# A change to a kernel

A Trainium2 kernel in raw Bass. Each change is traced through the code before it is run; then its result is given, and at the end why.

## The inputs

From the reference program:

~~~python
D_MODEL = 1024
BATCH = 1
SEQ = 1024
DEPTH = 2
DEC_BATCH = 8
DEC_SEQ = 8
PAST_LEN = 512
PAGE_SIZE = 128
N_A_LAYERS = DEPTH // 2
N_B_LAYERS = DEPTH - N_A_LAYERS
D_RNN = (D_MODEL * 5) // 4
RG_BLOCKS = 16
RG_BLOCK_W = D_RNN // RG_BLOCKS
RG_CONV_W = 4
RG_C = 8.0
N_HEADS = 16
HEAD_DIM = 64
Q_BLOCK = 128
D_FF = 3 * D_MODEL
FFN_CONV_W = 3
EPS = 1e-6
kernel_name = 'yoco_rglru_fox_convffn_step'
~~~

The reference program's inputs, by name, type and shape:

~~~text
x_prompt: float32 [1, 1024, 1024]
x_sample: float32 [8, 8, 1024]
c_prompt: float32 [1, 1024]
c_sample: float32 [8, 1024]
cache_k: float32 [40, 128, 16, 64]
cache_v: float32 [40, 128, 16, 64]
cache_logf: float32 [40, 128, 16]
page_table: int32 [8, 4]
state_rglru_conv: float32 [1, 8, 3, 1280]
state_rglru_h: float32 [1, 8, 1280]
state_ffn_conv: float32 [2, 8, 2, 6144]
mod_w: float32 [2, 1024, 6144]
mod_b: float32 [2, 6144]
norm_mix_g: float32 [2, 1024]
norm_ffn_g: float32 [2, 1024]
rg_w_in: float32 [1, 1024, 2560]
rg_conv_w: float32 [1, 4, 1280]
rg_conv_b: float32 [1, 1280]
rg_wa: float32 [1, 16, 80, 80]
rg_ba: float32 [1, 1280]
rg_wx: float32 [1, 16, 80, 80]
rg_bx: float32 [1, 1280]
rg_lambda: float32 [1, 1280]
rg_w_out: float32 [1, 1280, 1024]
kv_norm_g: float32 [1024]
kv_mod_w: float32 [1024, 2048]
kv_mod_b: float32 [2048]
kv_w: float32 [1024, 2064]
kv_b_f: float32 [16]
fa_wq: float32 [1, 1024, 1024]
fa_wo: float32 [1, 1024, 1024]
ffn_w_up: float32 [2, 1024, 6144]
ffn_conv_w: float32 [2, 3, 6144]
ffn_conv_b: float32 [2, 6144]
ffn_w_down: float32 [2, 3072, 1024]
final_norm_g: float32 [1024]
~~~

## The kernel

This version passes the check below. Parts that the changes do not touch are left out, as marked.

~~~python
from contextlib import ExitStack, contextmanager
import concourse.bass as bass
from concourse import mybir
ALU = mybir.AluOpType
ACT = mybir.ActivationFunctionType
F32 = mybir.dt.float32
F32R = mybir.dt.float32r
BF16 = mybir.dt.bfloat16
AX_X = mybir.AxisListType.X
P = 128
D = 1024
KT = D // P
SEQ = 1024
NB, TD = 8, 8
TS = NB * TD
PAD = 2
S0 = SEQ + PAD
T = S0 + TS
PC = S0 // 3
NV = 1 + NB
D_RNN = 1280
RT = D_RNN // P
RH = RT // 2
# ... lines 24 to 27 left out
NH, HD = 16, 64
PAGE, NPG = 128, 4
PAST = PAGE * NPG
EPS = 1e-6
NEG = -1e30
LOGS = HD + 4
RING = 4
# ... lines 35 to 44 left out
UNIT = KT * P
STRIP = 256
# ... lines 47 to 50 left out
MT = 2 * 6 * KT + 2 * KT
def mod_at(layer, chunk):
    return (layer * 6 + chunk) * KT
KV_SH, KV_SC = 2 * 6 * KT, 2 * 6 * KT + KT
NORMS = [(mod_at(0, SH1), mod_at(0, SC1)), (mod_at(0, SH2), mod_at(0, SC2)), (KV_SH, KV_SC),
# ... lines 56 to 59 left out
    _b0, _b1 = (P * _j) // RG_W, (P * _j + P - 1) // RG_W
    GATE_IN.append(list(range(RG_W * _b0 // P, (RG_W * (_b1 + 1) - 1) // P + 1)))
def bursts(unit):
    return 0 if unit % RT < 2 else BURST
# ... lines 64 to 75 stand in the diff
        self.sem, self.n, self.loop = sem, n, 0
    def next(self, k=1):
        self.n += k
        return self.n + self.loop
    def now(self):
        return self.n + self.loop
@contextmanager
def rounds(eng, trips, per):
    before = [(c, c.n, c.loop) for c in per]
# ... lines 85 to 91 left out
def trunk(nc, I, O):
# ... lines 93 to 110 left out
    TB = T * 4
    O_X, O_HN, O_R3, O_W, O_C = 0, KT * TB, 3 * KT * TB, 3 * KT * TB + 65408, 3 * KT * TB + 65408 + 6 * UNIT * 4
    X = at("X", O_X, [P, KT, T])
    HH = at("HH", O_HN, [P, KT, T], F32R)
    HL = at("HL", O_HN + KT * TB, [P, KT, T], F32R)
    w = Area(O_W, O_C)
    WRAW = w("WRAW", [P, 2, UNIT])
    WH = w("WH", [P, 2, UNIT], F32R)
    WL = w("WL", [P, 2, UNIT], F32R)
    c = Area(O_C, 212832)
    MOD = c("MOD", [P, MT, NV])
# ... lines 122 to 124 left out
    RS = c("RS", [P, T])
    ID = c("ID", [P, P])
    ONES = c("ONES", [P, P])
# ... lines 128 to 131 left out
    SPT = c("SPT", [P, 4, RT])
    H0 = c("H0", [P, RT, NB])
    KVB = c("KVB", [NH, 1])
# ... lines 135 to 140 stand in the diff
    RI = c("RI", [P, 4])
    CQ_OFF = c.off
    CQ = c("CQ", [P, KT, NH])
# ... lines 144 to 152 left out
    CUM_OFF = c.off
    CUM = c("CUM", [NH, SEQ])
    TNS = at("TNS", CUM_OFF, [P, KT, TS])
    CUMM = at("CUMM", CUM_OFF, [P, PAST + TS])
    CUMS = at("CUMS", RS_OFF, [P, PAST + TS])
    MKS = at("MKS", RS_OFF + 4 * (PAST + TS), [P, NB, TS])
# ... lines 159 to 166 stand in the diff
    ACC = n_("ACC", [P, T])
    MU = [at(f"MU{n}", O_R3 + (16384 + 4096 * n if n < 4 else 48000 + 4096 * (n - 4)), [P, 2, 512]) for n in range(8)]
    CTP = at("CTP", CUM_OFF + 2048, [P, KT, 32])
    MROW = at("MROW", CUM_OFF + 3072, [P, STRIP])
# ... lines 171 to 179 left out
    GW = r("GW", [P, 2, 2, 3, P])
# ... lines 181 to 187 left out
    YH = at("YH", O_HN, [P, RT, T], F32R)
    YL = at("YL", O_HN + RT * TB, [P, RT, T], F32R)
# ... lines 190 to 205 left out
    STG = kv("STG", [P, 2, T])
# ... lines 207 to 222 left out
    PT = a("PT", [P, 2, RING, 512])
# ... lines 224 to 227 left out
    VS = [b(f"VS_{e}", [P, KT, P]) for e in range(2)]
# ... lines 229 to 238 left out
    VB = [a(f"VB{n}", [P, NPG, D]) for n in range(2)]
    OS = a("OS", [P, 2 * P])
# ... lines 241 to 243 left out
    EAK = [w2(f"EAK{e}", [P, P]) for e in range(2)]
    EAP = w2("EAP", [P, P])
    KN = w2("KN", [P, KT, TS])
    VST = w2("VST", [P, KT, TS])
# ... lines 248 to 250 left out
    VB.append(b("VB2", [P, NPG, D]))
    VN = b("VN", [TS, D])
    SS = [b(f"SS{e}", [P, KEYS]) for e in range(2)]
    PTS = at("PTS", CUM_OFF, [P, NPG + 1, P])
    LFP = CUMM[:, 0:PAST]
    OH = at("OH", O_HN, [P, KT, T], F32R)
    OL = at("OL", O_R3, [P, KT, T], F32R)
# ... lines 258 to 260 left out
    XSC = nc.dram_tensor("x_kept", [P, KT, T], F32, kind="Internal").ap()
    NCS = nc.dram_tensor("logs", [NH, 2, SEQ], F32, kind="Internal").ap()
    PS = ctx.enter_context(nc.psum_tensor("PS", [P, 8 * 512], F32))
# ... lines 264 to 270 stand in the diff
        const_rows kq_in0 kq_in1 kq_in2 kq_in3 x_kept x_again v_in0 v_in1 s_ready max_done exp_done inv_done p_normed turned0 turned1 pt_act pt_dve weighed
        o_taken o_split0 os_ready cq_psum cq_done
        lfp_in lfn_in kb_in0 kb_in1 kb_in2 vb_in0 vb_in1 vb_in2 kn_in vst_in vn_psum vn_ready qx_ready cumm_ready
        sc_psum sc_nm sc_exp sc_ri sc_ptp sc_pt sc_o sc_os sc_back os_hi sconst o_ready y_out""".split()
    S = {n: ctx.enter_context(nc.semaphore(n)) for n in names}
    def bc_t(ap):
        return ap.unsqueeze(2).broadcast_to([ap.shape[0], NB, TD])
# ... lines 278 to 285 left out
    def prompt(slot, rows=P):
        return three(PS[0:rows, SLOT[slot]:SLOT[slot] + 1536])[:, :, 0:PC]
    def sample(slot, rows=P):
        o = SLOT[slot] + 1024 + PC
# ... lines 290 to 292 left out
    def _(sp):
        def weights(first, units, peel):
# ... lines 295 to 299 left out
            with sp.Fori(k, units // 2) as i:
# ... lines 301 to 313 left out
        def slices(unit):
            done = sum(bursts(n) for n in range(unit))
            for x in range(done, done + bursts(unit)):
# ... lines 317 to 319 left out
                elif i == 0:
                    sp.wait_ge(S["pair_free"] if x else S["dve_lo"], 2 + RH if x else KT + 1)
# ... lines 322 to 326 left out
        sp.dma_start(X[:], I["xT"].rearrange("k p t -> p k t")).then_inc(S["x_in"], 16)
# ... lines 328 to 429 left out
        sp.dma_start(X[:], XSC).then_inc(S["x_again"], 16)
        weights(UNITS_1 + 2, UNITS_2 - 2, False)
    @block.gpsimd
    def _(pool):
        pool.memset(ZERO[:], 0.0).then_inc(S["filled"], 1)
        pool.memset(ONES[:], 1.0).then_inc(S["filled"], 1)
        pool.memset(TINY[:], 1e-30).then_inc(S["filled"], 1)
        pool.wait_ge(S["filled"], 3)
        raw, hi = [Count(S["w_raw0"]), Count(S["w_raw1"])], Count(S["pool_hi"])
        used = {"A": Count(S["used_act"]), "D": Count(S["used_dve"]), "P": Count(S["used_pe"])}
        def split(u, who):
# ... lines 441 to 443 left out
            pool.tensor_tensor(WH[:, u, :], WRAW[:, u, :], ZERO[:].broadcast_to([P, UNIT]),
                               ALU.add).then_inc(hi.sem, 1)
            pool.wait_ge(hi.sem, hi.next())
            pool.tensor_tensor(WL[:, u, :], WRAW[:, u, :], WH[:, u, :].bitcast(F32),
                               ALU.subtract).then_inc(S["split_done"], 1)
# ... lines 449 to 455 left out
        def attention():
            for g in range(GROUPS):
                for a, qt in enumerate(TILE_QT[g % 2]):
                    for e in range(2):
# ... lines 460 to 462 left out
                        L = (qt + 1) * P
                        pool.tensor_tensor(tile[:, o:o + L], tile[:, o:o + L],
                                           RIN[:, t % 16:t % 16 + 1].broadcast_to([P, L]), ALU.mult)\
                            .then_inc(S["p_normed"], 1)
            for p in range(KT):
                pool.wait_ge(S["o_split0"], p + 1)
                pool.tensor_tensor(OL[:, p, 0:S0], OF[:, p, 0:S0], OH[:, p, 0:S0].bitcast(F32), ALU.subtract)\
                    .then_inc(S["o_ready"], 1)
        for item in order:
# ... lines 472 to 475 left out
            with rounds(pool, n, {raw[0]: 8 * len(whos), raw[1]: 8 * len(whos), hi: len(whos)}
                        | {used[w_]: whos.count(w_) for w_ in set(whos)}):
                for u, who in enumerate(whos):
                    split(u % 2, who)
    @block.tensor
    def _(pe):
        split = Count(S["split_done"])
# ... lines 483 to 489 stand in the diff
        def job(slot, wh, wl, xh, xl, kts, first=True, last=True, fresh=None):
            for n, k in enumerate(kts):
                if fresh:
                    pe.wait_ge(fresh.sem, fresh.next())
                for m, (lhs, rhs) in enumerate(((wh, xh), (wh, xl), (wl, xh))):
                    for c, (lo, hi) in enumerate(PIECES):
                        o = SLOT[slot] + 512 * c
                        mm = pe.matmul(PS[:, o:o + hi - lo], lhs(n), rhs[:, k, lo:hi],
                                       start=first and n == 0 and m == 0,
                                       stop=last and n == len(kts) - 1 and m == 2)
            return mm
        def unit_job(u, xh, xl, fresh=None):
# ... lines 502 to 524 stand in the diff
                unit_job(1, xh, xl)
                pairs -= 1
            with rounds(pe, pairs, {split: 2, free[0]: 1, free[1]: 1}):
                for u in range(2):
                    unit_job(u, xh, xl)
        def norm():
# ... lines 531 to 553 stand in the diff
            pe.wait_ge(sem, landed)
            if k == 0 and c > 1:
                pe.wait_ge(S["mods_tile"], c - 1)
            for j in range(4):
                mm = pe.matmul(PS[32 * j:32 * j + 32, o:o + STRIP], CTP[:, k, :],
                               buf[:, j // 2, j % 2 * STRIP:j % 2 * STRIP + STRIP], start=k == 0, stop=k == KT - 1,
                               skip_group_check=True)
            mm.then_inc(S["mods_used"], 1)
        def mod_turn(c):
            o = 3072 + 512 * (c % 2) + STRIP
            pe.wait_ge(S["mods_row"], c + 1)
            for h in range(2):
                mm = pe.transpose(PS[:, o + P * h:o + P * (h + 1)], MROW[:, P * h:P * (h + 1)], ID[:])
            mm.then_inc(S["mods_turned"], 1)
# ... lines 568 to 582 left out
        gate_w, xc = [Count(S["gate_w0"]), Count(S["gate_w1"])], Count(S["xc_ready"])
        for half in range(2):
            if half == 0:
                two_units()
# ... lines 587 to 592 left out
            for j in range(RH):
# ... lines 594 to 597 left out
                for u in range(2):
                    pe.wait_ge(free[u].sem, free[u].next())
                    for n, k in enumerate(kk):
                        for c, (lo, hi) in enumerate(PIECES):
                            mm = pe.matmul(PS[:, SLOT[u] + 512 * c:SLOT[u] + 512 * c + hi - lo], GW[:, (RH * half + j) % 2, u, n, :],
                                           XC[:, k, lo:hi], start=(n == 0), stop=(n == len(kk) - 1))
                    mm.then_inc(ready[u], 1)
        y = Count(S["y_ready"])
        def out_pair(fresh=None):
            for s in range(2):
                pe.wait_ge(free[s].sem, free[s].next())
                for u in range(2):
                    pe.wait_ge(split.sem, split.next())
                    mm = job(s, tiles(WH, u), tiles(WL, u), YH, YL, range(5 * u, 5 * u + 5), u == 0, u == 1,
                             fresh if s == 0 else None)
                    if u == 1:
                        mm.then_inc(ready[s], 1)
# ... lines 615 to 619 left out
        def ffn():
            def up(pairs):
                proj(HH, HL, pairs)
            def down():
                chunks = act_chunk.next(GC)
                with rounds(pe, 2, {split: 2, free[0]: 2, free[1]: 2}):
                    pe.wait_ge(act_chunk.sem, chunks)
                    for u in range(2):
                        pe.wait_ge(split.sem, split.next())
                        for s in range(2):
                            pe.wait_ge(free[s].sem, free[s].next())
# ... lines 631 to 633 left out
            def last_down():
                chunks = act_chunk.next(GC)
                for v in range(4):
# ... lines 637 to 640 left out
                    for part in (range(GC - 1), range(GC - 1, GC)):
                        for s in range(2):
                            if part[0] == 0:
                                pe.wait_ge(free[s].sem, free[s].next())
# ... lines 645 to 647 left out
                            mm = job(s, lambda n: WH[:, u, at_ + n * P:at_ + (n + 1) * P],
                                     lambda n: WL[:, u, at_ + n * P:at_ + (n + 1) * P], AH, AL, part,
                                     first=part[0] == 0, last=part[0] > 0)
                            if part[0]:
                                mm.then_inc(ready[s], 1)
            two_units()
            up(GC - 1)
            with rounds(pe, NG - 1, {split: 12, free[0]: 8, free[1]: 8, act_chunk: GC}):
                for u in range(2):
                    unit_job(u, HH, HL)
# ... lines 658 to 663 left out
        two_units()
        pe.wait_ge(split.sem, split.next())
        pe.wait_ge(free[0].sem, free[0].next())
        job(0, tiles(WH, 0), tiles(WL, 0), HH, HL, range(KT)).then_inc(ready[0], 1)
        split.next()
        proj(HH, HL, KT // 2 - 1)
        v_staged, v_kept = Count(S["v_staged"]), Count(S["v_kept"], -1)
        def turn_values(u, first=False):
# ... lines 672 to 675 left out
            for k in range(KT):
                mm = pe.transpose(PS[:, 3072 + k * P:3072 + (k + 1) * P], STG[:, u, k * P:(k + 1) * P], ID[:])
            mm.then_inc(S["v_turned"], 1)
        unit_job(0, HH, HL)
        unit_job(1, HH, HL)
        turn_values(0, first=True)
        with rounds(pe, KT // 2 - 1, {split: 2, free[0]: 1, free[1]: 1, v_staged: 2, v_kept: 2}):
            unit_job(0, HH, HL)
            turn_values(1)
# ... lines 685 to 691 stand in the diff
            o, L, q = 1024 * e, (qt + 1) * P, slice(qt * P, qt * P + P)
            if g % 2 == 0 and a == 0:
                pe.wait_ge(S[f"kq_in{n}"], 128 * (p // 2 + 1))
            if t > 1:
                pe.wait_ge(S["exp_done"], t - 1)
            for lo in range(0, L, 512):
                hi = min(L, lo + 512)
                pe.matmul(PS[:, o + lo:o + hi], Q1[n][:, q], K1[n][:, lo:hi], start=True, stop=False)
                pe.matmul(PS[:, o + lo:o + hi], Q2[n][0:LOGS, q], K2[n][0:LOGS, lo:hi], start=False, stop=True)
            pe.matmul(PS[:, o + L - P:o + L], IDB[:], MSKB[:], start=False, stop=True, skip_group_check=True)\
              .then_inc(S["s_ready"], 1)
        def turn_weights(g, i, e):
# ... lines 704 to 709 left out
            for n, qt in enumerate(BLOCKS[g % 2]):
                if qt >= kt:
                    tile, w_ = weights_of(g, qt, e)
                    mm = pe.transpose(PS[:, o + n * P:o + (n + 1) * P], tile[:, w_ + kt * P:w_ + (kt + 1) * P], ID[:])
            mm.then_inc(S[f"turned{e}"], 1)
        def weigh(g, i):
            st, p, kt, lo = STEP0[g] + i, g // 2, key_tile(g, i), first_column(g, i)
# ... lines 717 to 723 left out
            cuts = (lo, 512) if lo > 256 else (lo, (lo + 512) // 2, 512)
            for c, end in zip(cuts, cuts[1:]):
                for e in range(2):
                    rows = slice(HD * e, HD * e + HD)
                    mm = pe.matmul(PS[rows, o + c:o + end], VS[p % 2][:, kt, rows], PT[:, e, st % RING, c:end],
                                   start=(i == 0 and c == lo), stop=True, skip_group_check=True)
            mm.then_inc(S["weighed"], 1)
        def keys_by_queries(k):
# ... lines 732 to 745 left out
            for c, end in ((0, 256), (256, KEYS)):
                for j in range(4):
                    rows = slice(32 * j, 32 * j + 32)
                    mm = pe.matmul(PS[rows, o + c:o + end], EAK[e][:, rows], CUMS[:, c:end], start=False, stop=True,
                                   skip_group_check=True)
            mm.then_inc(S["sc_psum"], 1)
        def turn_request(k):
# ... lines 753 to 755 left out
            pe.transpose(PS[0:TS, 2560:2560 + P], SS[k % 2][:, PAST:KEYS], ID[:]).then_inc(S["sc_ptp"], 1)
        def heads(v, j):
            return v.rearrange("p (f j c) -> p j f c", f=2, j=4)[:, j]
        def weigh_request(k):
            pe.wait_ge(S["sc_pt"], k + 1)
            pe.wait_ge(S[f"vb_in{k % 3}"], 64 * (k // 3 + 1))
            for g in range(NPG + 1):
                for j in range(4):
                    rows = slice(32 * j, 32 * j + 32)
                    if g < NPG:
                        mm = pe.matmul(PS[rows, 3072:3328], PTS[:, g, rows], heads(VB[k % 3][:, g, :], j), start=(g == 0),
                                       stop=False, skip_group_check=True)
                    else:
                        mm = pe.matmul(PS[rows, 3072:3328], PTS[0:TS, g, rows], heads(VN[:], j), start=False, stop=True,
                                       skip_group_check=True)
            mm.then_inc(S["sc_o"], 1)
        def turn_back(k):
# ... lines 773 to 775 left out
            for f in range(2):
                mm = pe.transpose(PS[:, 3584 + f * P:3584 + (f + 1) * P], OS[:, f * P:(f + 1) * P], ID[:])
            mm.then_inc(S["sc_back"], 1)
        for u in range(2):
            pe.wait_ge(free[u].sem, free[u].now() + 1)
# ... lines 781 to 805 left out
        for k in range(KT):
            mm = pe.transpose(PS[0:TS, 2048 + k * P:2048 + (k + 1) * P], VST[:, k, :], ID[:])
        mm.then_inc(S["vn_psum"], 1)
# ... lines 809 to 828 left out
    def _(act):
        ready, free = [Count(S["ready0"]), Count(S["ready1"])], [S["free0"], S["free1"]]
        sq_free, x_done, var, tn = Count(S["dve_acc"]), Count(S["x_done"]), Count(S["dve_var"]), Count(S["dve_tn"])
        spread = Count(S["rs_psum"])
        me = Count(S["act_self"])
        for n in range(2):
            act.sem_inc(S[f"kv_out{n}"], 16)
            act.sem_inc(S[f"split_out{n}"], 64)
            act.sem_inc(S[f"v_out{n}"], 16)
        def chain(ins):
            ins.then_inc(me.sem, 1)
            act.wait_ge(me.sem, me.next())
        def got(s):
            act.wait_ge(ready[s].sem, ready[s].next())
            act.sem_inc(S["used_act"], 1)
        def squares(made=None):
            with rounds(act, KT // 2, {sq_free: 2} | ({made: 2} if made else {})) as i:
                for u in range(2):
                    if made:
                        act.wait_ge(made.sem, made.next())
                    act.wait_ge(sq_free.sem, sq_free.next())
# ... lines 850 to 871 stand in the diff
            high(n)
        act.wait_ge(S["consts"], 16 * N_CONSTS)
        act.wait_ge(S["filled"], 3)
# ... lines 875 to 882 left out
        conv_free, pair_free, tanh_ = Count(S["conv_free"]), Count(S["pair_free"]), Count(S["act_tanh"])
        for jt in range(2):
            act.dma_start(GW[:, jt], I["rg_gate_w"][jt]).then_inc(S[f"gate_w{jt}"], 16)
        for half in range(2):
            if half:
                act.wait_ge(S["pair_free"], 2 + RH - 1)
            with rounds(act, RH, {ready[0]: 1, ready[1]: 1, conv_free: 1}) as j:
                got(0)
                act.wait_ge(conv_free.sem, conv_free.next())
                act.activation(three(RU[:, 3:3 + S0]), prompt(0), ACT.Copy)
                ru = RU[:, 3 + S0:WU].rearrange("p (b t) -> p b t", b=NB)
                act.activation(ru[:, :, 0:3], RHALO[:, j + RH * half, :].rearrange("p (b t) -> p b t", b=NB), ACT.Copy)
                act.activation(ru[:, :, 3:3 + TD], req(sample(0)), ACT.Copy).then_inc(free[0], 1)
                got(1)
                act.activation(three(YG[:, j + RH * half, 0:S0]), prompt(1), ACT.Gelu_apprx_tanh)
                act.activation(YG[:, j + RH * half, S0:T], sample(1), ACT.Gelu_apprx_tanh).then_inc(free[1], 1)
            for j in range(RH):
# ... lines 900 to 904 left out
                act.activation(rs[:, S0:T], sample(0), ACT.Sigmoid, bias=RGP[:, jt, 5:6]).then_inc(free[0], 1)
                act.wait_ge(ready[1].sem, ready[1].next())
                act.activation(three(ri[:, 0:S0]), prompt(1), ACT.Sigmoid, bias=RGP[:, jt, 6:7])
                act.activation(ri[:, S0:T], sample(1), ACT.Sigmoid, bias=RGP[:, jt, 6:7]).then_inc(free[1], 1)
                if jt + 2 < RT:
                    act.dma_start(GW[:, jt % 2], I["rg_gate_w"][jt + 2]).then_inc(S[f"gate_w{jt % 2}"], 16)
                act.wait_ge(free[0], ready[0].now() + 1)
                act.wait_ge(free[1], ready[1].now() + 1)
# ... lines 913 to 916 left out
                act.activation(rq, rs, ACT.Sqrt, bias=TINY[:]).then_inc(S["act_sqrt"], 1)
                if half:
                    act.activation(YH[:, j, :], YG[:, j, :], ACT.Copy).then_inc(S["y_hi"], 1)
# ... lines 920 to 922 left out
        with act.Fori(RH, RT) as k:
            act.activation(YH[:, k, :], YG[:, k, :], ACT.Copy).then_inc(S["y_hi"], 1)
        act.wait_ge(S["rst_out"], 32)
        act.dma_start(X[:], I["xT"].rearrange("k p t -> p k t")).then_inc(S["x_back"], 16)
# ... lines 927 to 931 left out
        def ffn(layer):
            def chunk(n, c):
                act.wait_ge(act_rdy.sem, act_rdy.next())
                for s in range(2):
# ... lines 936 to 942 left out
                    act.activation(FC[:, s, S0:T], sample(s), ACT.Identity, **par).then_inc(free[s], 1)
# ... lines 944 to 946 left out
                act.activation(AH[:, c, :], FC[:, 0, :], ACT.Copy).then_inc(S["f_hi"], 1)
# ... lines 948 to 974 left out
        def staged(s, where):
            act.wait_ge(out[s].sem, out[s].next(16))
            act.activation(three(STG[:, s, 0:S0]), prompt(s), ACT.Copy)
            act.activation(STG[:, s, S0:T], sample(s), ACT.Copy).then_inc(me.sem, 1)
            act.wait_ge(me.sem, me.next())
            act.dma_start(where, STG[:, s, :]).then_inc(out[s].sem, 16)
        def halves_out(s, to, i):
            act.wait_ge(free[s], ready[s].now() + 1)
# ... lines 983 to 1012 left out
        def values_split(u, pair):
            act.wait_ge(v_turned.sem, v_turned.next())
            act.wait_ge(vout[u].sem, vout[u].next(16))
            act.activation(VSP[:, u].rearrange("p k c -> p (k c)"), PS[:, 3072:4096], ACT.Copy).then_inc(v_kept.sem, 1)
# ... lines 1017 to 1019 left out
        def value_unit(s, j):
            got(s)
            staged(s, O["kv"][j + KT])
            act.sem_inc(free[s], 1)
            act.sem_inc(S["v_staged"], 1)
# ... lines 1025 to 1039 left out
        act.wait_ge(S["dve_lo"], 4 * KT + 1)
        act.dma_start(XSC, X[:]).then_inc(S["x_kept"], 16)
        with rounds(act, KT // 2, {ready[0]: 1, ready[1]: 1} | {o: 64 for o in parts}) as i:
            for s in range(2):
# ... lines 1044 to 1048 left out
                act.activation(QS[:, i * 2 + s, :], sample(s), ACT.Copy, scale=float(HD) ** -0.5).then_inc(S["k_hi"], 2)
                halves_out(s, QSC, i)
        act.drain().then_inc(S["q_ready"], 2)
        def weights_turned(g, i):
            st, lo = STEP0[g] + i, first_column(g, i)
# ... lines 1054 to 1056 left out
            act.activation(PT[:, 0, st % RING, lo:512], PS[:, 2048 + lo:2560], ACT.Copy).then_inc(S["pt_act"], 1)
        def exps(g, a, e):
            qt, t = TILE_QT[g % 2][a], 8 * g + 2 * a + e
            tile, o = weights_of(g, qt, e)
            L = (qt + 1) * P
# ... lines 1062 to 1066 left out
        def output(g):
# ... lines 1068 to 1071 left out
            for n in range(2):
                at_ = BLOCKS[g % 2][2 * n]
                ins = act.activation(blocks[:, at_:at_ + 2, :],
                                     PS[:, o + 256 * n:o + 256 * n + 256].rearrange("p (a x) -> p a x", a=2), ACT.Copy)
            ins.then_inc(S["o_taken"], 1)
# ... lines 1077 to 1087 left out
        def output_hi(k):
            act.activation(OH[:, k, 0:S0], OF[:, k, 0:S0], ACT.Copy).then_inc(S["o_split0"], 1)
# ... lines 1090 to 1094 left out
        def turned_request(k):
            act.wait_ge(S["sc_ptp"], k + 1)
            act.activation(PTS[:, 0:NPG, :].rearrange("p g q -> p (g q)"), PS[:, 2048:2048 + PAST], ACT.Copy)
            act.activation(PTS[0:TS, NPG, :], PS[0:TS, 2560:2560 + P], ACT.Copy).then_inc(S["sc_pt"], 1)
        def weighed_request(k):
            act.wait_ge(S["sc_ri"], k + 1)
            act.wait_ge(S["sc_o"], k + 1)
            act.activation(OS[:], PS[:, 3072:3328], ACT.Copy, scale=RI[:, k % 2:k % 2 + 1]).then_inc(S["sc_os"], 1)
        def heads_back(k):
            act.wait_ge(S["sc_back"], k + 1)
            for f in range(2):
                for e in range(2):
                    dst, src = own_heads(OH, k, f, e)
                    ins = act.activation(dst, src, ACT.Copy)
            ins.then_inc(S["os_hi"], 1)
        exps_request(0)
        act.wait_ge(S["vn_psum"], 1)
        act.activation(VN[:], PS[0:TS, 2048:2048 + D], ACT.Copy).then_inc(S["vn_ready"], 1)
# ... lines 1113 to 1124 left out
        for s in range(2):
            ready[s].next(KT // 2)
        act.wait_ge(S["os_ready"], NB)
# ... lines 1128 to 1133 stand in the diff
        act.wait_ge(S["y_out"], 16 * KT)
    @block.vector
# ... lines 1136 to 1142 stand in the diff
        def chain(ins):
            ins.then_inc(me.sem, 1)
            dve.wait_ge(me.sem, me.next())
        def got(s):
            dve.wait_ge(ready[s].sem, ready[s].next())
        def add_square(u):
            dve.wait_ge(sq.sem, sq.next())
            TT(ACC[:], ACC[:], SQ[:, u, :], ALU.add).then_inc(accs.sem, 1)
            dve.wait_ge(accs.sem, accs.next())
        def rms():
            got(0)
# ... lines 1154 to 1172 stand in the diff
        def scaled_samples(n):
            sh, sc = NORMS[n]
            chain(TT(TNS[:], X[:, :, S0:T], RS[:, S0:T].unsqueeze(1).broadcast_to([P, KT, TS]), ALU.mult))
            t = TNS[:].rearrange("p k (b t) -> p k b t", b=NB)
            by, plus = (MOD[:, c:c + KT, 1:NV].unsqueeze(3).broadcast_to([P, KT, NB, TD]) for c in (sc, sh))
            chain(TT(t, t, by, ALU.mult))
            TT(t, t, plus, ALU.add).then_inc(S["dve_tns"], 1)
# ... lines 1180 to 1196 stand in the diff
                    dve.wait_ge(los.sem, los.now())
                    scaled(n, k + 2)
        def residual(s, k, gate, per_unit=1):
            got(s)
            if s == 1 or per_unit == 1:
                dve.sem_inc(S["used_dve"], 1)
            TT(req(XS[:, s, :]), req(sample(s)), bc_t(MOD[:, gate + k, 1:NV]), ALU.mult)\
              .then_inc(me.sem, 1)
            STT(three(X[:, k, 0:S0]), prompt(s), MOD[:, gate + k, 0:1], three(X[:, k, 0:S0]),
                ALU.mult, ALU.add).then_inc(free[s], 1)
            dve.wait_ge(me.sem, me.next())
            TT(X[:, k, S0:T], X[:, k, S0:T], XS[:, s, :], ALU.add).then_inc(S["x_done"], 1)
        var = Count(S["dve_var"])
        dve.sem_inc(S["dve_acc"], 2)
        dve.sem_inc(S["dve_lo"], 1)
        dve.sem_inc(S["conv_free"], 1)
        dve.sem_inc(S["pair_free"], 2)
        dve.sem_inc(S["act_ready"], 1)
        dve.wait_ge(S["consts"], 16 * N_CONSTS)
        chain(dve.memset(CTP[:], 0.0))
        chain(dve.tensor_copy(IDB[:], ID[:]))
        chain(dve.tensor_copy(MSKB[:], CQ[:].rearrange("p q h -> p (q h)")))
        dve.wait_ge(S["sigmoid"], 1)
        TT(CTP[:, :, 0:NV], CT[:], SG[:], ALU.mult).then_inc(S["silu"], 1)
# ... lines 1221 to 1223 left out
        chain(TSC(z, e, 2.0, None, ALU.add))
        chain(dve.reciprocal(z, z))
        chain(TT(z, z, e, ALU.mult))
        chain(TT(z2, z, z, ALU.mult))
# ... lines 1228 to 1235 left out
        TSC(SPT[:, 1, :], SP4[:], -2.0, None, ALU.mult).then_inc(S["sp_done"], 1)
        dve.sem_inc(free[0], 1)
# ... lines 1238 to 1257 left out
        dve.sem_inc(free[1], 1)
# ... lines 1259 to 1269 left out
        def all_mods():
# ... lines 1271 to 1273 left out
            for layer in range(2):
                for chunk in (G1, G2):
                    m = mod_at(layer, chunk)
                    ins = TSC(MOD[:, m:m + KT, :], MOD[:, m:m + KT, :], 1.0, None, ALU.add)
            ins.then_inc(S["mods_done"], 1)
        dve.wait_ge(S["dve_lo"], KT + 1)
# ... lines 1280 to 1282 left out
        for half in range(2):
            if half:
                dve.wait_ge(ready[1].sem, ready[1].now())
            for j in range(RH):
# ... lines 1287 to 1289 left out
                dve.wait_ge(free[0], ready[0].now() + 1)
                ru = RU[:, 3 + S0:WU].rearrange("p (b t) -> p b t", b=NB)
                xp, xs = XC[:, j, 0:S0], req(XC[:, j, S0:T])
                TSC(xp, RU[:, 0:S0], RGP[:, jt, 0:1], RGP[:, jt, 4:5], ALU.mult, ALU.add).then_inc(me.sem, 1)
                TSC(xs, ru[:, :, 0:TD], RGP[:, jt, 0:1], RGP[:, jt, 4:5], ALU.mult, ALU.add).then_inc(me.sem, 1)
                me.next(2)
                for k in (1, 2, 3):
                    dve.wait_ge(me.sem, me.now())
                    STT(xp, RU[:, k:k + S0], RGP[:, jt, k:k + 1], xp, ALU.mult, ALU.add).then_inc(me.sem, 1)
# ... lines 1299 to 1453 left out
        def rows_of_ones(sets):
            rows = slice(HD, LOGS)
            for s in sets:
                for x, c in ((K2[s], -1.0), (Q2[s], 1.0)):
                    ins = TSC(x[rows, :], ONES[rows, 0:1].broadcast_to([LOGS - HD, SEQ]), c, None, ALU.mult)
            ins.then_inc(S["const_rows"], 1)
# ... lines 1460 to 1475 left out
        def weights_turned(g, i):
            st, lo = STEP0[g] + i, first_column(g, i)
# ... lines 1478 to 1480 left out
            dve.tensor_copy(PT[:, 1, st % RING, lo:512], PS[:, 2560 + lo:3072]).then_inc(S["pt_dve"], 1)
# ... lines 1482 to 1494 left out
        def queries(k):
# ... lines 1496 to 1500 left out
            TSC(EAK[k % 2][:], EAP[:], BM[:, k:k + 1], None, ALU.mult).then_inc(S["qx_ready"], 1)
        def logs():
# ... lines 1503 to 1508 left out
            TT(CNM[:], CN[:].unsqueeze(1).broadcast_to([P, NB, TD]), bc_t(BM[:]), ALU.mult).then_inc(S["cumm_ready"], 1)
# ... lines 1510 to 1527 left out
        def softmax(k):
# ... lines 1529 to 1531 left out
            chain(TSC(SS[e][:], PS[:, 1024 * e + 256:1024 * e + 256 + KEYS], CQS[:, k:k + 1], None, ALU.add))
            chain(TT(SS[e][:, PAST:KEYS], SS[e][:, PAST:KEYS], MKS[:, k, :], ALU.add))
# ... lines 1534 to 1538 left out
        def heads_low(k):
            dve.wait_ge(S["os_hi"], k + 1)
            for f in range(2):
                for e in range(2):
                    hi, src = own_heads(OH, k, f, e)
                    ins = TT(own_heads(OL, k, f, e)[0], src, hi.bitcast(F32), ALU.subtract)
            ins.then_inc(S["os_ready"], 1)
        dve.wait_ge(S["cq_psum"], 1)
        chain(TT(CQT[:], req(PS[:, 1024:1024 + TS]), MQ[:].unsqueeze(1).broadcast_to([P, NB, TD]), ALU.mult))
        dve.tensor_reduce(CQS[:], CQT[:], AX_X, ALU.add).then_inc(S["cq_done"], 1)
# ... lines 1549 to 1557 left out
        heads_low(NB - 1)
        dve.wait_ge(S["x_again"], 16)
        last_residuals(mod_at(1, G1))
# ... lines 1561 to 1566 stand in the diff
_OUTS = {"yT": (KT, P, T), "kv": (2 * KT, P, T), "lf": (NH, T), "ncum": (NH, 2, SEQ), "rst": (P, RT, 3 * NV), "hst": (P, RT, NV),
         "fst": (2, P, 2 * FT, 2 * NV)}
def _layouts(d):
# ... lines 1570 to 1580 left out
    units = []
    w_in, w_out = a["rg_w_in"][0], a["rg_w_out"][0]
    for j in range(RT):
        units += [unit(cols(w_in, D_RNN + P * j, D_RNN + P * j + P)), unit(cols(w_in, P * j, P * j + P))]
    for o in range(KT):
        units += [unit(cols(w_out, P * o, P * o + P, 5 * P * h, 5 * P * h + 5 * P)) for h in range(2)]
# ... lines 1587 to 1658 left out
def kernel(**inputs):
# ... lines 1660 to 1663 left out
    arrays, ins, outs = {}, {}, {}
    for name, v in _layouts(inputs).items():
        arrays[f"in_{name}"] = np.ascontiguousarray(v)
        ins[name] = nc.dram_tensor(f"in_{name}", v.shape, mybir.dt.from_np(v.dtype), kind="ExternalInput").ap()
    for name, shape in _OUTS.items():
        outs[name] = nc.dram_tensor(f"out_{name}", shape, F32, kind="ExternalOutput").ap()
# ... lines 1670 to 1683 left out
~~~

## The check

Each version is built for the chip and then run in the instruction-level simulator with its race detector on. The run must end, and the outputs must be finite and agree with the reference within bounds. A version can fail by a data race, a semaphore race, a deadlock, NaN or inf, wrong values, a read of memory that it has not written, or a refusal by the build. The simulator fills memory that was never written with NaN and refuses most reads of bytes that still belong to an earlier tile.

## Change 1, to the kernel above

~~~diff
--- before.py
+++ after.py
@@ -64,12 +64,14 @@
 def chunk_ended(unit):
     done = 2 * KT + sum(bursts(n) for n in range(unit + 1))
     return done // KT - 1 if done // KT > (done - bursts(unit)) // KT else None
-SPREAD = ((0, 3), (3, 6), (6, 9))
-def position(j):
-    return min(P * j, T - P)
+QUARTER = 273
+ROOT_AT = (0, 1536, 2048, 2560)
+def quarter(j):
+    return min(QUARTER * j, T - QUARTER)
 U_RG, U_OUT, U_FFN, U_LF, U_D = 2 * RT, 2 * KT, 2 * FT + NG * GC, 2, KT
 UNITS_1 = U_RG + U_OUT + U_FFN + U_LF + 3 * U_D
 UNITS_2 = U_D + U_FFN
+SHARED = 5
 PIECES = ((0, PC), (PC, 2 * PC), (2 * PC, T))
 class Count:
     def __init__(self, sem, n=0):
@@ -135,6 +137,7 @@
     CT = c("CT", [P, KT, NV])
     SG = c("SG", [P, KT, NV])
     ZERO = c("ZERO", [P, 1])
+    WARM = c("WARM", [P, 1])
     TINY = c("TINY", [P, 1])
     NM = c("NM", [P, 4])
     SUM = c("SUM", [P, 4])
@@ -159,8 +162,7 @@
     n_ = Area(O_R3, O_W)
     TN = n_("TN", [P, 2, T])
     n_.off = O_R3 + 2 * TB
-    DIAG = n_("DIAG", [P, 9, P])
-    S9 = n_("S9", [P, 4, 9])
+    SV = n_("SV", [P, 4, QUARTER])
     assert n_.off <= O_R3 + 16384
     n_.off = O_R3 + 2 * GC * TB
     SQ = n_("SQ", [P, 2, T])
@@ -264,7 +266,7 @@
     SLOT = (0, 1536)
     names = """w_raw0 w_raw1 pool_hi split_done used_pe used_act used_dve ready0 ready1 free0 free1
         mu0 mu1 mu2 mu3 mu4 mu5 mu6 mu7 ms0 ms1 ms2 ms3 ms4 ms5 mods_used consts filled sigmoid silu mods_row mods_turned mods_tile mods_done lam_exp sp_done x_in
-        act_sq dve_acc dve_var rs_root rs_diag rs_psum act_root act_hi dve_tn dve_tns dve_lo act_self dve_self
+        act_sq dve_acc dve_var rs_root rs_rows rs_psum act_root hi_part act_his act_hi dve_tn dve_tns dve_lo act_self dve_self
         rg_halo gate_w0 gate_w1 conv_free xc_ready act_tanh act_sqrt pair_free
         y_hi y_ready x_done x_back rst_out ffn_in ffn_out f_conv f_gelu f_prod f_hi act_ready
         kv_out0 kv_out1 k_hi split_out0 split_out1 v_staged v_turned v_kept v_out0 v_out1 lf_e lf_ready lf_out cum_out q_ready
@@ -483,7 +485,8 @@
         free = [Count(S["free0"]), Count(S["free1"])]
         ready = [S["ready0"], S["ready1"]]
         acc, hn, hh = Count(S["dve_acc"], 2), Count(S["dve_lo"], 1), Count(S["act_hi"])
-        sq, diag = Count(S["act_sq"]), Count(S["rs_diag"])
+        sq, rows_done = Count(S["act_sq"]), Count(S["rs_rows"])
+        part, his = Count(S["hi_part"]), Count(S["act_his"])
         act_chunk = Count(S["act_ready"], 1)
         def tiles(t, u):
             return lambda n: t[:, u, n * P:(n + 1) * P]
@@ -502,23 +505,48 @@
             pe.wait_ge(split.sem, split.next())
             pe.wait_ge(free[u].sem, free[u].next())
             job(u, tiles(WH, u), tiles(WL, u), xh, xl, range(KT), fresh=fresh).then_inc(ready[u], 1)
-        def two_units():
+        def two_units(roots_in_psum=True):
+            def part_of(k, u, pieces, lows):
+                for m, (w_, x) in enumerate(((WH, HL),) if lows else ((WH, HH), (WL, HH))):
+                    for c in pieces:
+                        lo, hi = PIECES[c]
+                        o = SLOT[u] + 512 * c
+                        mm = pe.matmul(PS[:, o:o + hi - lo], w_[:, u, k * P:(k + 1) * P], x[:, k, lo:hi],
+                                       start=k == 0 and m == 0 and not lows, stop=k == KT - 1 and lows)
+                return mm
             for u in range(2):
                 pe.wait_ge(split.sem, split.next())
+            if roots_in_psum:
+                for c in range(2):
+                    pe.wait_ge(part.sem, part.next())
+                    part_of(0, 0, (c,), False)
+            for u in range(2):
                 pe.wait_ge(free[u].sem, free[u].next())
-            for k in range(KT):
-                for m, (w_, x) in enumerate(((WH, HH), (WL, HH), (WH, HL))):
-                    if m == 0:
-                        pe.wait_ge(hh.sem, hh.next())
-                    if m == 2:
-                        pe.wait_ge(hn.sem, hn.next())
-                    for u in range(2):
-                        for c, (lo, hi) in enumerate(PIECES):
-                            o = SLOT[u] + 512 * c
-                            mm = pe.matmul(PS[:, o:o + hi - lo], w_[:, u, k * P:(k + 1) * P], x[:, k, lo:hi],
-                                           start=k == 0 and m == 0, stop=k == KT - 1 and m == 2)
-                        if k == KT - 1 and m == 2:
-                            mm.then_inc(ready[u], 1)
+            pe.wait_ge(hh.sem, hh.next())
+            for u in range(roots_in_psum, 2):
+                part_of(0, u, (0, 1), False)
+            pe.wait_ge(hh.sem, hh.next())
+            for u in range(2):
+                part_of(1, u, (0, 1), False)
+            pe.wait_ge(his.sem, his.next())
+            for k in range(2):
+                for u in range(2):
+                    part_of(k, u, (2,), False)
+            for k in range(2):
+                pe.wait_ge(hn.sem, hn.next())
+                for u in range(2):
+                    part_of(k, u, (0, 1, 2), True)
+            for k, units in [(k, (0, 1)) for k in range(2, SHARED)] + [(k, (u,)) for u in range(2) for k in range(SHARED, KT)]:
+                if units[0] == 0:
+                    pe.wait_ge(hh.sem, hh.next())
+                for u in units:
+                    part_of(k, u, (0, 1, 2), False)
+                if units[0] == 0:
+                    pe.wait_ge(hn.sem, hn.next())
+                for u in units:
+                    mm = part_of(k, u, (0, 1, 2), True)
+                    if k == KT - 1:
+                        mm.then_inc(ready[u], 1)
         def proj(xh, xl, pairs, fresh=None):
             if fresh:
                 unit_job(0, xh, xl, fresh)
@@ -531,23 +559,18 @@
             pe.wait_ge(acc.sem, acc.next(KT - 1))
             acc.next()
             pe.wait_ge(free[0].sem, free[0].next())
-            for j in range(9):
-                pe.matmul(PS[:, 1524 + j:1525 + j], ACC[:, position(j):position(j) + P], ONES[:, 0:1],
-                          start=j == 0, stop=True, skip_group_check=True)
+            for j in range(4):
+                pe.matmul(PS[32 * j:32 * j + 32, 0:QUARTER], ONES[:, 0:32], ACC[:, quarter(j):quarter(j) + QUARTER],
+                          start=True, stop=True, skip_group_check=True)
             pe.wait_ge(sq.sem, sq.next(KT))
-            for j in range(9):
-                mm = pe.matmul(PS[:, 1524 + j:1525 + j], SQ[:, 1, position(j):position(j) + P], ONES[:, 0:1],
+            for j in range(4):
+                mm = pe.matmul(PS[32 * j:32 * j + 32, 0:QUARTER], ONES[:, 0:32], SQ[:, 1, quarter(j):quarter(j) + QUARTER],
                                start=False, stop=True, skip_group_check=True)
             mm.then_inc(ready[0], 1)
-            for c, (a, b) in enumerate(SPREAD):
-                pe.wait_ge(diag.sem, diag.next())
-                for lo, hi in ((a, min(b, 8)), (8, b)):
-                    if hi > lo:
-                        n = min(P * hi, T) - P * lo
-                        mm = pe.matmul(PS[:, 512 * c + P * (lo - a):512 * c + P * (lo - a) + n], ONES[:],
-                                       DIAG[:].rearrange("p j x -> p (j x)")[:, P * hi - n:P * hi], start=lo == a, stop=True,
-                                       skip_group_check=True)
-                mm.then_inc(S["rs_psum"], 1)
+            pe.wait_ge(rows_done.sem, rows_done.next())
+            for j, o in enumerate(ROOT_AT):
+                pe.matmul(PS[:, o:o + QUARTER], ID[:, 32 * j:32 * j + 1].broadcast_to([P, P]), SV[:, 2, :],
+                          start=True, stop=True).then_inc(S["rs_psum"], 1)
         def mod_product(x, buf, sem, landed):
             c, k = x // KT, x % KT
             o = 3072 + 512 * (c % 2)
@@ -685,7 +708,7 @@
             unit_job(1, HH, HL)
             turn_values(0)
         turn_values(1)
-        two_units()
+        two_units(roots_in_psum=False)
         proj(HH, HL, KT // 2 - 1)
         def scores(g, a, e):
             p, n, qt, t = g // 2, 2 * (g // 2 % 2) + e, TILE_QT[g % 2][a], 8 * g + 2 * a + e
@@ -850,22 +873,34 @@
                     act.activation(SQ[:, u, :], X[:, i * 2 + u, :], ACT.Square).then_inc(S["act_sq"], 1)
         def roots():
             ready[0].next()
+            act.activation(WARM[:], ZERO[:], ACT.Sqrt)
             act.wait_ge(var.sem, var.next())
-            act.activation(S9[:, 1, :], S9[:, 0, :], ACT.Sqrt).then_inc(S["rs_root"], 1)
-            for c, (a, b) in enumerate(SPREAD):
-                act.wait_ge(spread.sem, spread.next())
-                n = min(P * b, T) - P * a
-                ins = act.activation(RS[:, P * a:P * a + n], PS[:, 512 * c:512 * c + n], ACT.Copy)
-            ins.then_inc(S["act_root"], 1)
+            act.activation(SV[:, 1, :], SV[:, 0, :], ACT.Sqrt).then_inc(S["rs_root"], 1)
+        def kept(j):
+            act.wait_ge(spread.sem, spread.next())
+            a, b = QUARTER * j, min(QUARTER * j + QUARTER, T)
+            o = ROOT_AT[j] + a - quarter(j)
+            ins = act.activation(RS[:, a:b], PS[:, o:o + b - a], ACT.Copy)
+            if j == 3:
+                ins.then_inc(S["act_root"], 1)
         def high(n):
             for k in range(KT):
-                act.wait_ge(tn.sem, tn.next())
                 sh = NORMS[n][0] + k
-                ins = act.activation(HH[:, k, 0:S0], TN[:, k % 2, 0:S0], ACT.Identity, bias=MOD[:, sh, 0:1])
-                if k == 0:
+                if k == 0 and n != 3:
+                    for j in range(4):
+                        kept(j)
+                        act.wait_ge(tn.sem, tn.next())
+                        a, b = QUARTER * j, min(QUARTER * j + QUARTER, S0)
+                        ins = act.activation(HH[:, 0, a:b], TN[:, 0, a:b], ACT.Identity, bias=MOD[:, sh, 0:1])
+                        if j in (1, 2):
+                            ins.then_inc(S["hi_part"], 1)
+                else:
+                    act.wait_ge(tn.sem, tn.next())
+                    ins = act.activation(HH[:, k, 0:S0], TN[:, k % 2, 0:S0], ACT.Identity, bias=MOD[:, sh, 0:1])
+                ins.then_inc(S["act_hi"], 1)
+                if k == 1:
                     act.wait_ge(S["dve_tns"], n + 1)
-                    ins = act.activation(HH[:, :, S0:T], TNS[:], ACT.Copy)
-                ins.then_inc(S["act_hi"], 1)
+                    act.activation(HH[:, :, S0:T], TNS[:], ACT.Copy).then_inc(S["act_his"], 1)
         def norm(n, sums=True):
             if sums:
                 roots()
@@ -1128,6 +1163,8 @@
         squares(x_done)
         ffn(1)
         roots()
+        for j in range(4):
+            kept(j)
         for k in range(KT):
             act.wait_ge(tn.sem, tn.next())
             act.dma_start(O["yT"][k], X[:, k, :]).then_inc(S["y_out"], 16)
@@ -1136,7 +1173,7 @@
     def _(dve):
         ready, free = [Count(S["ready0"]), Count(S["ready1"])], [S["free0"], S["free1"]]
         sq, root, hi = Count(S["act_sq"]), Count(S["act_root"]), Count(S["act_hi"])
-        roots = Count(S["rs_root"])
+        roots, spread = Count(S["rs_root"]), Count(S["rs_psum"])
         accs, los = Count(S["dve_acc"], 2), Count(S["dve_lo"], 1)
         me = Count(S["dve_self"])
         TT, TSC, STT = dve.tensor_tensor, dve.tensor_scalar, dve.scalar_tensor_tensor
@@ -1154,19 +1191,25 @@
             sq.next()
             dve.sem_inc(accs.sem, 1)
             accs.next()
-            v, r, y, z = (S9[:, n, :] for n in range(4))
-            TSC(v, PS[:, 1524:1533], 1.0 / D, EPS, ALU.mult, ALU.add).then_inc(S["dve_var"], 1)
+            v, r, y, z = (SV[:, n, :] for n in range(4))
+            TSC(v, PS[:, 0:QUARTER], 1.0 / D, EPS, ALU.mult, ALU.add).then_inc(S["dve_var"], 1)
             dve.wait_ge(var.sem, var.next())
             dve.wait_ge(roots.sem, roots.next())
             chain(dve.reciprocal(y, r))
             chain(STT(z, y, -0.5, y, ALU.mult, ALU.mult))
             chain(TT(z, z, v, ALU.mult))
-            chain(STT(y, z, 1.5, y, ALU.add, ALU.mult))
-            for a, b in SPREAD:
-                TT(DIAG[:, a:b, :], ID[:].unsqueeze(1).broadcast_to([P, b - a, P]),
-                   y[:, a:b].unsqueeze(2).broadcast_to([P, b - a, P]), ALU.mult).then_inc(S["rs_diag"], 1)
+            STT(y, z, 1.5, y, ALU.add, ALU.mult).then_inc(S["rs_rows"], 1)
+        def roots_kept():
             dve.wait_ge(root.sem, root.next())
             dve.sem_inc(free[0], 1)
+        def first_scaled(n):
+            for j in range(4):
+                a, b = QUARTER * j, min(QUARTER * j + QUARTER, S0)
+                o = ROOT_AT[j] + a - quarter(j)
+                dve.wait_ge(spread.sem, spread.next())
+                STT(TN[:, 0, a:b], X[:, 0, a:b], MOD[:, NORMS[n][1], 0:1], PS[:, o:o + b - a], ALU.mult, ALU.mult)\
+                    .then_inc(S["dve_tn"], 1)
+            roots_kept()
         def scaled(n, k):
             sc = NORMS[n][1] + k
             STT(TN[:, k % 2, 0:S0], X[:, k, 0:S0], MOD[:, sc, 0:1], RS[:, 0:S0], ALU.mult, ALU.mult).then_inc(S["dve_tn"], 1)
@@ -1180,17 +1223,21 @@
         def lowered(n, k):
             dve.wait_ge(hi.sem, hi.next())
             sh = NORMS[n][0] + k
+            ins = STT(HL[:, k, 0:S0], TN[:, k % 2, 0:S0], MOD[:, sh, 0:1], HH[:, k, 0:S0].bitcast(F32), ALU.add, ALU.subtract)
             if k == 0:
-                TT(HL[:, :, S0:T], TNS[:], HH[:, :, S0:T].bitcast(F32), ALU.subtract)
-            STT(HL[:, k, 0:S0], TN[:, k % 2, 0:S0], MOD[:, sh, 0:1], HH[:, k, 0:S0].bitcast(F32), ALU.add, ALU.subtract)\
-                .then_inc(los.sem, 1)
+                dve.wait_ge(S["act_his"], n + 1)
+                ins = TT(HL[:, :, S0:T], TNS[:], HH[:, :, S0:T].bitcast(F32), ALU.subtract)
+            ins.then_inc(los.sem, 1)
             los.next()
         def norm(n, sums=True):
             if sums:
                 rms()
-            scaled(n, 0)
+            if n != 3:
+                first_scaled(n)
+            else:
+                scaled(n, 0)
+            scaled(n, 1)
             scaled_samples(n)
-            scaled(n, 1)
             for k in range(KT):
                 lowered(n, k)
                 if k + 2 < KT:
@@ -1561,6 +1608,7 @@
         dve.wait_ge(xdone.sem, xdone.next(KT))
         ffn(1)
         rms()
+        roots_kept()
         for k in range(KT):
             STT(X[:, k, :], X[:, k, :], NGAIN[:, 5, k:k + 1], RS[:], ALU.mult, ALU.mult).then_inc(S["dve_tn"], 1)
 N_CONSTS = 11
~~~

### Trace

1. Hunks in order.
- `SPREAD`/`position` give way to `QUARTER = 273`, `ROOT_AT = (0, 1536, 2048, 2560)` (banks 0, 3, 4, 5), `quarter(j)`; `SHARED = 5`.
- New `WARM` [P,1] in area `c`.
- `DIAG`, `S9` give way to `SV` [P,4,273] at `O_R3 + 2*TB`.
- Semaphores: `rs_diag` becomes `rs_rows`; `hi_part`, `act_his` new.
- PE counters for these.
- PE `two_units`: split into `part_of`, early matmuls into slot 0 after `hi_part`.
- PE `norm`: sums into `PS[32j:32j+32, 0:273]`, then four broadcast matmuls to `ROOT_AT`.
- The query `two_units(roots_in_psum=False)`.
- ACT: `roots` gains a warm Sqrt; `kept(j)` copies PSUM to `RS`; `high` works in quarters for k = 0.
- ACT tail: four `kept`.
- DVE: `spread` counter; `rms` on `SV`; `roots_kept`, `first_scaled` reading PSUM.
- DVE `lowered`, `norm` reordered; tail `roots_kept`.

2. Numbers. S0 = 1026, T = 1090, PC = 342, TB = 4360. `quarter` gives 0, 273, 546, min(819, 817) = 817. For j = 3, `kept` has a = 819, b = 1090, o = 2560 + 2 = 2562, length 271, ending at 2833, inside the 273 columns written from 2560. `first_scaled` has b = 1026, columns 2562:2769. Column a maps to offset a − quarter(j), so the indices line up. `SV` takes 4·273·4 = 4368 bytes from 8720, ending at 13088, under the assert's 16384. `WARM` is 4 bytes per partition; the area total cannot be formed from the printed lines.

3. PE `norm` sums. Four matmuls with `start=True` go into bank 0, each in its own quadrant. The Trainium skill page "PSUM — Partial Sum Buffer" says a first matmul clears written-bits only in the quadrants it writes, so group j does not clear group j−1. The second loop (`start=False`) adds `SQ[:, 1]`. All 128 partitions of columns 0:273 are written before `mm.then_inc(ready[0], 1)`, and DVE's `got(0)` precedes `TSC(v, PS[:, 0:QUARTER], ...)`. The sums are complete when read.

4. Overwrite of bank 0 by the j = 0 broadcast. PE waits `rs_rows` ≥ 1, incremented by the last `STT(y, ...)`, which follows `dve.wait_ge(var.sem, var.next())` on the PSUM read. The stationary operand `ID[:, 32j:32j+1]` broadcast selects partition 32j of `SV[:, 2, :]` = `y`, which holds quarter j. Values are right. The stationary operand has a step of 0 along the free dimension; whether the build accepts that, the Trainium skill does not say. Banks 3–5 belong to slot 1 (1536:3072) and `norm` waits only on `free[0]`; that slot's earlier readers are residual or squares producers that feed `ACC` through `x_done`, while the first norm's `dve.sem_inc(free[1], 1)` context is left out.

5. Who reads the broadcast results? Each matmul does `.then_inc(S["rs_psum"], 1)`, so the first norm takes `rs_psum` to 1, 2, 3, 4.
- ACT `kept(j)`: `act.wait_ge(spread.sem, spread.next())`, then `act.activation(RS[:, a:b], PS[:, o:o + b - a], ACT.Copy)`.
- DVE `first_scaled`: `dve.wait_ge(spread.sem, spread.next())`, then `STT(TN[:, 0, a:b], ..., PS[:, o:o + b - a], ...)`.
Both counters start at 0. For j = 0 both wait `rs_psum` ≥ 1 and both read `PS[:, 0:273]`, bank 0, all four quadrants.

6. Does anything order those two reads? ACT's instructions before `kept(0)`: the Sqrt with `rs_root`, then the `rs_psum` wait. The wait on `tn` (`dve_tn`) comes after `kept(j)`, so it does not hold the copy back. DVE before its first `STT`, within `rms()` and `first_scaled`: the `rs_rows` instruction, then the `rs_psum` wait. The wait on `act_root` is in `roots_kept()`, after the loop. No semaphore from either engine precedes the other's read, and both are released by the same increment.
- j = 1: ACT's `kept(1)` follows `dve_tn` ≥ 1, which covers DVE's j = 0 only. DVE's j = 1 read of bank 3 (1536:1809) needs only `rs_psum` ≥ 2. Unordered again.
- j = 2: bank 4, 2048:2321, likewise. j = 3: bank 5, ACT 2562:2833 and DVE 2562:2769, likewise.
The same PSUM page states that ScalarE and VectorE on one bank and quadrant at once collide, read against read included, with wrong data for the readers. In the old code only ACT read these banks, and DVE read `RS` in SBUF after `act_root`. This is a PSUM bank conflict that nothing orders, met in the first norm.

7. Early matmuls in `two_units`. `hi_part` is incremented by the `HH` quarters j = 1, 2. After value 1, PE writes piece 0 to bank 0 (0:342), reading `HH[:, 0, 0:342]`, made by quarters 0 and 1. DVE's bank-0 read is covered by ACT's `dve_tn` wait; ACT's `kept(0)` precedes the incrementing instruction in its strict FIFO queue and carries no increment of its own. After value 2, piece 1 goes to bank 1 (512:854), reading 342:684, covered by quarters up to 819. Banks 3–5 are written only after `free[0]`, which `roots_kept` raises after `act_root` and after its own STTs were issued, and after `act_hi` ≥ 1, which follows `dve_tn` ≥ 4. That last wait closes DVE's reads of slot 1.

8. Accumulation flags. `start` holds for k = 0, m = 0, not lows: piece 0/1 of unit 0 early (or in `range(False, 2)`), unit 1 in `range(True, 2)`, piece 2 at k = 0 after `act_his`. Each piece has its own bank, one start each; `stop` falls on k = 7 lows. `hh` is waited 2 + 3 (k = 2..4) + 3 (k = 5..7, unit 0) = 8 times, `hn` 2 + 3 + 3 = 8. ACT increments `act_hi` 8 times and `act_his` once per norm. `ready[0]` and `ready[1]` each rise once at k = 7. Counts agree.

9. Deadlock? ACT k = 0 needs `dve_tn` 1–4 (from `first_scaled`, needing only PE). DVE `roots_kept` needs `kept(3)`, which needs `dve_tn` ≥ 3: available. `scaled(n,1)` gives 5, `scaled_samples` gives `dve_tns`; ACT k = 1 then writes the sample `HH` and `act_his`. `lowered(n,0)` waits `act_hi` and `act_his` ≥ n+1, both reachable. `dve_tn` per norm is 4 + 1 + 6 = 11, ACT waits 4 + 7 = 11; for n = 3 both are 8, and no `hi_part` is raised or awaited. No cycle forms.

10. Remaining accesses. `WARM` reads `ZERO` after `filled` ≥ 3 and is never read; successive writes on ACT lie a whole norm apart with waits between. At the tail only ACT reads the banks, `roots_kept` orders `RS` before the final `STT`. `RS` reads in `scaled(n,1)` follow `act_root`.

11. Weighing. The counts, flags and indices hold. The fault present on every schedule is step 6: ACT's `kept(j)` and DVE's `first_scaled` read the same PSUM bank after the same `rs_psum` value with no order between them, first at bank 0 in norm 0. A refusal of the step-0 stationary operand would come earlier but nothing printed shows it. The run should stop on a PSUM bank conflict.

Verdict before the run: it fails with a data race (chance of passing: 17 in 100).

### Result

The version failed with a data race.

~~~text
PsumBankConflict: PSUM bank conflict (core 0): DVE READ(PS) and the earlier Activation READ(PS) both use PSUM bank 0, partitions 0-31, and nothing orders them: the earlier instruction is Activation instruction #14 and engine DVE is only synchronized with Activation instructions through #13.
Prior Instruction I-11569 : ACT Activation wait:S[rs_psum]>=1 out=[dt.float32@RS_58_set:[[1090, 128], [1, 273]]] in=[dt.float32@PS_set:[[4096, 128], [1, 273]], 0, 1, 0] func=ActivationFunctionType.Copy 
Current Instruction I-13944 : DVE TensorScalarPtr wait:S[rs_psum]>=1 out=[dt.float32@TN_91_set:[[2180, 128], [1, 273]]] in=[dt.float32@X_49_set:[[8720, 128], [1, 273]], dt.float32@MOD_55_set+72:[[1008, 128], [1, 1]], dt.float32@PS_set:[[4096, 128], [1, 273]]] op0=AluOpType.mult reverse0=False op1=AluOpType.mult reverse1=False apply_transpose=False is_tensor_scalar_addr=False is_scalar_tensor_tensor=True is_tensor_tensor_scan=False negate_second_output=False  update:S[dve_tn]++1
~~~

## Trying a fix

Step 6 found this fault. In the message, Activation #14 (I-11569) is the copy in `kept(0)`, the DVE instruction (I-13944) is the first `STT` of `first_scaled`, and both wait only for `rs_psum` ≥ 1 before reading bank 0. Taking the `dve_tn` wait before `kept(j)` orders all four quarters.

~~~diff
--- before.py
+++ after.py
@@ -889,6 +889,6 @@
                 if k == 0 and n != 3:
                     for j in range(4):
+                        act.wait_ge(tn.sem, tn.next())
                         kept(j)
-                        act.wait_ge(tn.sem, tn.next())
                         a, b = QUARTER * j, min(QUARTER * j + QUARTER, S0)
                         ins = act.activation(HH[:, 0, a:b], TN[:, 0, a:b], ACT.Identity, bias=MOD[:, sh, 0:1])
~~~

Each copy now follows the `STT` on its own bank, while DVE's next quarter reads another bank. No count changes. No cycle forms: the four `STT`s need only `rs_psum`, and `roots_kept` waits for `act_root` after them. The tail has no such DVE reads. The remaining risk is a second fault in the reordered matmuls of `two_units` or in slot 1's reuse, likely ordered through `x_done` and `act_sq`. A pass is favoured. Chance of passing: 80 in 100.

The patched version passed the check.

The run confirms that taking the `dve_tn` wait before `kept(j)` removes the conflict in all four quarters, with no further fault in the simulator; the patched version was not run on a chip. It cures the fault: ACT's copy of a quarter now follows DVE's read of the same bank. The direct PSUM read of the change stays. Given up is only the overlap of those two reads; the copy of one quarter may still overlap DVE's read of the next, in another bank. The forecast's order for slot 1 rests on left-out lines.

## Why change 1 failed

The rule is that of the Trainium skill page "PSUM — Partial Sum Buffer": two engines may not use one bank and quadrant unordered, reads against reads included. Before the change only ACT read the broadcast result, and DVE read `RS` in SBUF after `act_root`.

The result on a chip could be harmed too, where the two reads overlap in time: that page reports a collision error and mostly wrong data for colliding readers (not run for this kernel).

The trace in hindsight. The trace's forecast was right, and steps 5 and 6 decided it. In step 6, the sentence that no semaphore from either engine precedes the other's read is too broad: DVE has waited for `rs_root` and ACT for `dve_var`, but both are raised before the reads of the broadcast and so do not order them. Another remark in step 6 is false and changes nothing in the verdict: it says that in the old code only ACT read these banks, but the old broadcast lay in banks 0 to 2 (`512 * c`) and DVE read the sums at `PS[:, 1524:1533]` in bank 2; only the broadcast result was read by ACT alone. The conflicts listed for banks 3, 4 and 5 follow from the code, but the run stopped at bank 0; the patched version orders those reads as well. In step 9, `kept(3)` now needs `dve_tn` ≥ 4 in the first norm instead of 3, which `first_scaled` still raises before `roots_kept()`, so no cycle forms. Step 4's doubt over the step-0 stationary operand is settled for the build, which accepted it. Step 4's ordering of slot 1's earlier readers rested on left-out lines; it also counts squares producers among those readers, but `squares` reads `X` in SBUF. Step 10's remark that at the tail only ACT reads the banks overlooks DVE's `rms()`, which reads the sums in bank 0; `rs_rows` orders that read before the broadcast. The patch leaves the broadcast matmuls and step 7's early bank-0 write unchanged, and they are shown to pass in the simulator only.

To carry over. When a change moves a read from an SBUF copy to the PSUM source, list every engine that reads or writes that bank and quadrant. Two readers waiting on the same producer increment are not ordered with each other by it, so, unless something else orders them, one must wait on the other, read the SBUF copy, or read from another bank or quadrant.
